# A change to a kernel

A Trainium2 kernel in Tile. Each change is traced through the code before it is run; then its result is given, and at the end why.

## The inputs

From the reference program:

~~~python
D_MODEL = 1024
BATCH = 1
SEQ = 2048
DEPTH = 1
GRID_W = 64
CTX_LEN = 256
N_HEADS = 8
N_KV_HEADS = 2
HEAD_DIM = 64
KV_GROUP = N_HEADS // N_KV_HEADS
ATTN_WIDTH = N_HEADS * HEAD_DIM
KV_WIDTH = N_KV_HEADS * HEAD_DIM
WINDOW = 128
BLOCK = 128
ROPE_THETA = 10000.0
POOL_WINDOWS = (2, 4, 8, 16)
N_POOL_GROUPS = 4
POOL_WIDTH = D_MODEL - ATTN_WIDTH
POOL_GROUP_DIM = POOL_WIDTH // N_POOL_GROUPS
MIX_WIDTH = ATTN_WIDTH + POOL_WIDTH
IN_COLS = ATTN_WIDTH + 2 * KV_WIDTH + POOL_WIDTH
N_EXPERTS = 64
TOP_K = 8
N_EXPERT_GROUPS = 8
EXPERTS_PER_GROUP = N_EXPERTS // N_EXPERT_GROUPS
TOPK_GROUPS = 4
D_EXPERT = 256
D_SHARED = 256
ROUTED_SCALE = 2.5
EXPERT_BLOCK = 128
EPS = 1e-6
kernel_name = "hybrid_window_gqa_pool_moe_dit_layer"
F32 = jnp.float32
_drawn_inputs = setup_inputs
def setup_inputs(seed: int = 0) -> dict:
    key = jax.random.key(seed)
    ks = jax.random.split(key, 24)
    D, L = D_MODEL, DEPTH
    def nrm(k, shape, scale):
        return jax.random.normal(k, shape, F32) * scale
    return {
        "x": nrm(ks[0], (BATCH, SEQ, D), 1.0),
        "c": nrm(ks[1], (BATCH, D), 1.0),
        "ctx": nrm(ks[2], (BATCH, CTX_LEN, D), 1.0),
        "c_ctx": nrm(ks[3], (D,), 1.0),
        "w_ada": nrm(ks[4], (L, D, 6 * D), 0.5 * D ** -0.5),
        "b_ada": nrm(ks[5], (L, 6 * D), 0.02),
        "norm1_g": 1.0 + nrm(ks[6], (L, D), 0.05),
        "norm2_g": 1.0 + nrm(ks[7], (L, D), 0.05),
        "w_in": nrm(ks[8], (L, D, IN_COLS), D ** -0.5),
        "attn_sink": nrm(ks[9], (L, N_HEADS), 0.5),
        "pool_w": nrm(ks[10], (L, N_POOL_GROUPS, POOL_GROUP_DIM, POOL_GROUP_DIM), POOL_GROUP_DIM ** -0.5),
        "pool_scale": 1.0 + nrm(ks[11], (L, POOL_WIDTH), 0.1),
        "w_out": nrm(ks[12], (L, MIX_WIDTH, D), MIX_WIDTH ** -0.5),
        "w_router": nrm(ks[13], (L, D, N_EXPERTS), D ** -0.5),
        "router_bias": nrm(ks[14], (L, N_EXPERTS), 0.01),
        "w_gate": nrm(ks[15], (L, N_EXPERTS, D, D_EXPERT), D ** -0.5),
        "w_up": nrm(ks[16], (L, N_EXPERTS, D, D_EXPERT), D ** -0.5),
        "w_down": nrm(ks[17], (L, N_EXPERTS, D_EXPERT, D), D_EXPERT ** -0.5),
        "ws_gate": nrm(ks[18], (L, D, D_SHARED), D ** -0.5),
        "ws_up": nrm(ks[19], (L, D, D_SHARED), D ** -0.5),
        "ws_down": nrm(ks[20], (L, D_SHARED, D), D_SHARED ** -0.5),
        "final_g": 1.0 + nrm(ks[21], (D,), 0.05),
    }
def setup_inputs(seed=0):
    import zlib
    import numpy as np
    out = dict(_drawn_inputs(seed))
    spreads = {}
    factors = {'attn_sink': 8.0}
    for name, (base, spread) in spreads.items():
        noise = np.random.default_rng([zlib.crc32(name.encode()), seed]).standard_normal(out[name].shape)
        drawn = base * np.exp(spread * noise) if base else spread * noise
        out[name] = __import__('jax').numpy.asarray(drawn.astype(out[name].dtype))
    for name, factor in factors.items():
        out[name] = (out[name] * factor).astype(out[name].dtype)
    return out
~~~

## The kernel

This version passes the check below. Parts that the changes do not touch are left out, as marked.

~~~python
import functools
from contextlib import ExitStack
import numpy as np
import concourse.bass as bass
import concourse.tile as tile
from concourse import mybir
from concourse._compat import with_exitstack
F32 = mybir.dt.float32
F32R = mybir.dt.float32r
BF = mybir.dt.bfloat16
I32 = mybir.dt.int32
AF = mybir.ActivationFunctionType
OP = mybir.AluOpType
AX = mybir.AxisListType
PSUM = bass.MemoryType.PSUM
DRAM = bass.MemoryType.DRAM
P = 128
D = 1024
S = 2048
NT = S // P
CTX = 256
NH = 8
NKV = 2
HD = 64
QW = NH * HD
KW = NKV * HD
ZW = 1280
NE = 64
DE = 256
EPS = 1e-6
BIG = 1.0e30
WINDOWS = (2, 4, 8, 16)
SROWS = S + P
CAPS = [640, 640, 560, 512, 512, 480, 448, 432, 432, 416, 384, 384, 384, 384, 368, 368,
        352, 352, 336, 336, 336, 320, 320, 304, 304, 304, 288, 288, 288, 288] + [256] * 28 + [128] * 6
SH0 = 2
def shape_constants():
    f = np.float32
    rows = np.repeat(np.arange(S // 64), 64).astype(f)
    cols = np.tile(np.arange(64), S // 64).astype(f)
    inv = (f(10000.0) ** (-np.arange(16, dtype=f) / f(16))).astype(f)
    ar = rows[:, None] * inv[None]
    ac = cols[:, None] * inv[None]
# ... lines 44 to 57 left out
    before = np.broadcast_to((g[None, :] < g[:, None]).astype(f).reshape(1, 64), (P, 64))
# ... lines 59 to 67 left out
C_ID, C_TRI, C_EDGE = 0, 128, 256
C_EB = C_EDGE + 64
C_BEF = C_EB + NE
C_W = C_BEF + 64
C_ECOL = C_W
C_ITEM = C_ECOL + 68
C_MASK = C_ITEM + 192
def bcast(ap, n=P):
    return bass.AP(tensor=ap.tensor, offset=ap.offset, ap=[[0, n]] + [list(a) for a in ap.ap[1:]])
@with_exitstack
def layer(ctx: ExitStack, tc, a, rope, cpack, out, stop=99):
    nc = tc.nc
    V, G, A, T, SY = nc.vector, nc.gpsimd, nc.scalar, nc.tensor, nc.sync
    x = a["x"][0]
    dp = ctx.enter_context(tc.tile_pool(name="dscr", bufs=1, space=DRAM))
    MODS = dp.tile([2, 6 * D], F32, name="MODS")
    Qd = dp.tile([NT, P, NH * P], F32, name="Qd")
    Kd = dp.tile([P, 2, NKV, CTX + S], F32, name="Kd")
    Vd = dp.tile([CTX + S, NKV * P], F32, name="Vd")
    Dd = dp.tile([P, 2, 4, S], F32, name="Dd")
    WOd = dp.tile([P, 2, 8, D], F32, name="WOd")
    X2 = dp.tile([SROWS, D], F32, name="X2")
    ACC = dp.tile([SROWS, D], F32, name="ACC")
    TAB = dp.tile([NE * S, 2], F32, name="TAB")
    XT = dp.tile([NT, P, D], F32, name="XT")
    const = ctx.enter_context(tc.tile_pool(name="const", bufs=1))
    cst = const.tile([P, C_W], F32, name="cst")
    SY.dma_start(cst, cpack[:, :C_W])
    ident = cst[:, C_ID:C_ID + P]
    tri = const.tile([P, P], BF, name="tri")
    V.tensor_copy(tri, cst[:, C_TRI:C_TRI + P])
    onesb = const.tile([P, P], BF, name="onesb")
    V.memset(onesb, 1.0)
    tok = const.tile([P, NT], I32, name="tok")
    G.iota(tok, pattern=[[P, NT]], base=0, channel_multiplier=1)
    pays = const.tile([P, NT, 8, 2], F32, name="pays")
    V.tensor_copy(pays[:, :, :, 0].bitcast(I32), tok[:, :, None].to_broadcast([P, NT, 8]))
    zt = const.tile([P, 32], F32, name="zt")
    V.memset(zt, 0.0)
    dmy = const.tile([P, 1], I32, name="dmy")
    G.iota(dmy, pattern=[[0, 1]], base=S, channel_multiplier=1)
    V.tensor_copy(zt.rearrange("p (b t) -> p b t", t=2)[:, :, 0].bitcast(I32), dmy.to_broadcast([P, 16]))
    nsink = const.tile([P, NH], F32, name="nsink")
    def init_tables(pool):
        zero = pool.tile([P, D], F32, name="raw")
        G.memset(zero, 0.0)
        wait_for(SY.dma_start(X2[S:SROWS, :], zero), tail["w_in"])
        wait_for(SY.dma_start(ACC[S:SROWS, :], zero), tail["w_in"])
        SY.dma_start(nsink, bcast(a["attn_sink"]))
        V.tensor_scalar(nsink, nsink, -1.0, None, op0=OP.mult)
        wait_for(SY.dma_start(TAB.rearrange("(e p b) t -> p e (b t)", e=NE, p=P),
                              zt[:, None, :].to_broadcast([P, NE, 32])), tail["w_in"])
    def split(hi, lo, src, E=V):
        return (A.activation(hi, src, AF.Copy),
                E.tensor_tensor(lo, src, hi.bitcast(F32), op=OP.subtract))
    def mm3(ps, lh, ll, rh, rl, first=True, last=True):
        T.matmul(ps, lh, rh, start=first, stop=False)
        T.matmul(ps, lh, rl, start=False, stop=False)
        T.matmul(ps, ll, rh, start=False, stop=last)
    def rstd_of(pool, ssq, tag=""):
        n = ssq.shape[1]
        v = pool.tile([P, n], F32, name="rv" + tag)
        V.tensor_scalar(v, ssq, 1.0 / D, EPS, op0=OP.mult, op1=OP.add)
        t = pool.tile([P, n], I32, name="rt" + tag)
        V.tensor_scalar(t, v.bitcast(I32), 1, None, op0=OP.logical_shift_right)
        y = pool.tile([P, n], F32, name="ry" + tag)
        V.tensor_scalar(y.bitcast(I32), t, -1.0, float(0x5F3759DF), op0=OP.mult, op1=OP.add)
        h = pool.tile([P, n], F32, name="rh" + tag)
        V.tensor_scalar(h, v, -0.5, None, op0=OP.mult)
        w = pool.tile([P, n], F32, name="rw" + tag)
        for _ in range(3):
            if n == 1:
                V.scalar_tensor_tensor(w, y, h, y, op0=OP.mult, op1=OP.mult)
            else:
                V.tensor_tensor(w, y, h, op=OP.mult)
                V.tensor_tensor(w, w, y, op=OP.mult)
            V.scalar_tensor_tensor(y, w, 1.5, y, op0=OP.add, op1=OP.mult)
        return y
    tail = {}
    def queue_after(later, earlier):
        tc.add_manual_dep(later.ins, earlier.ins.name, mybir.DependencyInfo(
            mybir.DependencyClass.NoSync, mybir.DependencyReason.DATA), reason="order of issue")
    def wait_for(later, earlier):
        tc.add_manual_dep(later.ins, earlier.ins.name, mybir.DependencyInfo(
            mybir.DependencyClass.Sync, mybir.DependencyReason.DATA), reason="room on the queues")
    def norm_mod(pool, small, xt, am, bm, name, E=G, store=None, bufs=1):
        h = pool.tile([P, D], F32, name=name, bufs=bufs)
        ssq = small.tile([P, 1], F32, name="ssq")
        tail["square"] = A.activation(h, xt, AF.Square, accum_out=ssq)
        if store is not None:
            store[0].dma_start(store[1], xt)
        r = rstd_of(small, ssq)
        V.scalar_tensor_tensor(h, xt, r, am, op0=OP.mult, op1=OP.mult)
        E.tensor_tensor(h, h, bm, op=OP.add)
        return h
    with ExitStack() as ph:
        wp = ph.enter_context(tc.tile_pool(name="p_w", bufs=1))
        hp = ph.enter_context(tc.tile_pool(name="p_h", bufs=1))
        qp = ph.enter_context(tc.tile_pool(name="p_pool", bufs=1))
        sp = ph.enter_context(tc.tile_pool(name="p_s", bufs=1))
        small = ph.enter_context(tc.tile_pool(name="p_small", bufs=2))
        pq = ph.enter_context(tc.tile_pool(name="p_q", bufs=2, space=PSUM))
        pt = ph.enter_context(tc.tile_pool(name="p_t", bufs=3, space=PSUM))
        pm = ph.enter_context(tc.tile_pool(name="p_m", bufs=1, space=PSUM))
        cs = sp.tile([P, 2, 8], F32, name="cs")
        craw = sp.tile([P, 2, 8], F32, name="craw")
        SY.dma_start(craw[:, 0, :], a["c"].rearrange("o (p j) -> p (o j)", j=8))
        SY.dma_start(craw[:, 1, :], a["c_ctx"].rearrange("(p j) -> p j", j=8))
        A.activation(cs, craw, AF.Exp, scale=-1.0)
        V.tensor_scalar(cs, cs, 1.0, None, op0=OP.add)
        V.reciprocal(cs, cs)
        V.tensor_tensor(cs, cs, craw, op=OP.mult)
        wada = a["w_ada"][0].rearrange("(p j) n -> p j n", j=8)
        wih = wp.tile([P, 8, ZW], F32R, name="wih")
        wil = wp.tile([P, 8, ZW], F32R, name="wil")
        am = hp.tile([P, D], F32, name="am")
        bm = hp.tile([P, D], F32, name="bm")
        def load_x(src):
            xt = hp.tile([P, D], F32, name="xt", bufs=2)
            SY.dma_start(xt, src)
            return xt
        def token_tile(xt, am_, bm_, E=G):
            h = norm_mod(hp, small, xt, am_, bm_, "h", E)
            hh, hl = [], []
            for u in range(2):
                ps = pt.tile([P, 4, P], F32, name="tr")
                for k in range(4):
                    T.transpose(ps[:, k, :], h[:, (4 * u + k) * P:(4 * u + k + 1) * P], ident)
                hi = hp.tile([P, 4, P], F32R, name="hh", bufs=4)
                lo = sp.tile([P, 4, P], F32R, name="hl", bufs=4)
                split(hi, lo, ps)
                hh += [hi[:, k] for k in range(4)]
                hl += [lo[:, k] for k in range(4)]
            return hh, hl
        def store_kv(ps_k, ps_v, t0, rp):
            kr = sp.tile([P, NKV, 2, HD], F32, name="kr")
            vo = sp.tile([P, NKV, 2, HD], F32R, name="vo", bufs=2)
# ... lines 205 to 212 left out
            ps = pt.tile([P, 4, P], F32, name="tr")
            for v in range(NKV):
                T.transpose(ps[:, v, :], kr[:, v].rearrange("p a b -> p (a b)"), ident)
            ko = sp.tile([P, 2, NKV, P], F32R, name="ko", bufs=2)
            split(ko[:, 0], ko[:, 1], ps[:, :NKV, :])
            SY.dma_start(Kd[:, :, :, t0:t0 + P], ko.bitcast(F32))
        with tc.tile_pool(name="p_early", bufs=1, side="right") as ep:
            amc = ep.tile([P, D], F32, name="amc")
            bmc = ep.tile([P, D], F32, name="bmc")
            ng = bmc
            cs4 = sp.tile([P, 4, 8], F32R, name="cs4")
            split(cs4[:, 0:2], cs4[:, 2:4], cs)
            both = sp.tile([4, 2], F32, name="both")
            V.tensor_tensor(both, ident[0:4, 0:2], ident[0:4, 2:4], op=OP.add)
            bas = {}
            for m in (1, 0):
                bas[m] = sp.tile([P, NH * P], F32, name="qo", bufs=2)[0:4]
                V.memset(bas[m], 0.0)
            for m, n in enumerate((2, 3, 0, 1)):
                sl = slice(n * 512, (n + 1) * 512)
                c0 = 0 if m % 2 else 640
                ps = pq.tile([P, 1024], F32, name="qkv")
                for j0 in range(0, 8, 2):
                    wa = ep.tile([P, 2, 512], F32, name="wa", bufs=6)
# ... lines 237 to 247 left out
                mr = hp.tile([P, 512], F32, name="hh", bufs=4)[0:4]
                V.tensor_tensor(mr, ps[:4, :512], bas[n // 2][:, (n % 2) * 512:(n % 2) * 512 + 512], op=OP.add)
                half = slice((n % 2) * 512, (n % 2) * 512 + 512)
                for r in range(2):
                    pb = pt.tile([P, 512], F32, name="tr")
# ... lines 253 to 259 left out
            for c0, c1 in ((512, ZW), (0, 512)):
                for k in range(8):
                    wr = ep.tile([P, 2, 512], F32, name="wa", bufs=6).rearrange("p a b -> p (a b)")[:, :c1 - c0]
                    tail["w_in"] = SY.dma_start(wr, a["w_in"][0, k * P:(k + 1) * P, c0:c1])
                    split(wih[:, k, c0:c1], wil[:, k, c0:c1], wr, G if k % 3 == 1 else V)
            for i in range(2):
                hh, hl = tok_c
                ps = pq.tile([P, 1024], F32, name="qkv")
# ... lines 268 to 273 left out
        with tc.tile_pool(name="p_late", bufs=1, reuse_waits="tile", side="right") as lp:
            pT = {}
            g1 = lp.tile([P, D], F32, name="g1")
            pwT = lp.tile([P, 4, P], F32, name="pwT")
            onesf = lp.tile([P, P], F32, name="onesf")
            V.memset(onesf, 1.0)
            def mods_late(n):
                sl = slice(n * 512, (n + 1) * 512)
                acc = lp.tile([P, 512], F32, name="macc")
                for j0 in range(0, 8, 2):
                    wa = lp.tile([P, 2, 512], F32, name="wa", bufs=2)
# ... lines 285 to 291 left out
                ps = pm.tile([P, 512], F32, name="pp")
                T.matmul(ps, onesf, acc, start=True, stop=True)
                ba = lp.tile([P, 512], F32, name="bab")
# ... lines 295 to 297 left out
                else:
# ... lines 299 to 301 left out
                    if n in (8, 9):
                        n2 = lp.tile([P, 512], F32, name="macc")[0:1]
# ... lines 304 to 306 left out
            def wout_prep(k):
                raw = lp.tile([P, D], F32, name="raw")
# ... lines 309 to 311 left out
                else:
                    for n in range(2):
                        ps = pm.tile([P, 512], F32, name="pp")
# ... lines 315 to 317 left out
                hi = lp.tile([P, D], F32R, name="whi")
                lo = lp.tile([P, D], F32R, name="wlo")
# ... lines 320 to 322 left out
            def fold_prep():
                pw = lp.tile([P, 4, P], F32, name="raw")
                SY.dma_start(pw, a["pool_w"][0].rearrange("g c d -> c g d"))
                psc = lp.tile([P, 4], F32, name="psc")
                SY.dma_start(psc, a["pool_scale"][0].rearrange("(g c) -> c g", g=4))
                tw = pt.tile([P, 4, P], F32, name="tr")
                for g in range(4):
                    T.transpose(tw[:, g, :], pw[:, g, :], ident)
                V.tensor_tensor(pwT, tw, psc[:, :, None].to_broadcast([P, 4, P]), op=OP.mult)
            def chunk(ch):
                if ch < 7:
                    return max(256 * ch - 8, 0), 256 * ch + 248, pT[ch][:, :, :272], 8 if ch else 16
                if ch == 7:
                    return 1784, 1912, pT[7][:, :, :144], 8
                return 1912, S, pT[7][:, :, 128:], 8
            def pool_sums(ch):
                E = V if ch == 8 else G
                lo, hi, src, o = chunk(ch)
                ln = src.shape[2]
                pw[ch] = qp.tile([P, 4, 280], F32, name="pw", bufs=1)
                for g in range(4):
                    cur = src[:, g, :]
                    for lev in range(g + 1):
                        sh = 1 << lev
                        nx = pw[ch][:, g, :] if lev == g else qp.tile([P, 288], F32, name="ps%d" % (lev % 2))
# ... lines 348 to 357 left out
            def pool_diff(ch):
# ... lines 359 to 361 left out
                for h in range(2):
                    do = qp.tile([P, 2, 2, 264], F32R, name="do", bufs=2)
                    d = qp.tile([P, 2, 264], F32, name="dd")
# ... lines 365 to 377 left out
            for i in range(NT):
                rp = sp.tile([P, 2, 2, 2, 16], F32, name="rp", bufs=2)
                SY.dma_start(rp, rope[i * P:(i + 1) * P, :])
                hh, hl = nxt
                ps = pq.tile([P, 1024], F32, name="qkv")
# ... lines 383 to 385 left out
                pp = pm.tile([P, 512], F32, name="pp")
# ... lines 387 to 391 left out
                t1 = sp.tile([P, 10, 64], F32, name="t1")
                t2 = sp.tile([P, 10, 64], F32, name="t2")
# ... lines 394 to 400 left out
                qr = sp.tile([P, QW], F32, name="qr")
# ... lines 402 to 405 left out
                tq = pt.tile([P, 4, P], F32, name="tr")
                for k in range(4):
                    T.transpose(tq[:, k, :], qr[:, k * P:(k + 1) * P], ident)
                qo = sp.tile([P, NH, P], F32R, name="qo", bufs=2)
# ... lines 410 to 416 left out
                pr = sp.tile([P, 512], F32, name="pr")
                A.activation(pr, pp, AF.Copy)
                tp = pt.tile([P, 4, P], F32, name="tr")
# ... lines 420 to 422 left out
                if u == 0:
                    pT[ch] = qp.tile([P, 4, 280 if ch == 7 else 272], F32, name="pT", bufs=2)
# ... lines 425 to 447 left out
    def route(i, h2, idt, hT, wr, rb, small, pst, psm, tag):
        for u in range(2):
            tp = pst.tile([P, 4, P], h2.dtype, name="tr")
# ... lines 451 to 454 left out
        pl = psm.tile([P, 512], F32, name=tag)
        for k in range(8):
            T.matmul(pl[:, :NE], hT[:, k, :], wr[:, k, :], start=(k == 0), stop=(k == 7))
        sc = small.tile([P, NE], F32, name="sc")
        A.activation(sc, pl[:, :NE], AF.Exp, scale=-1.0)
        V.tensor_scalar(sc, sc, 1.0, None, op0=OP.add)
        V.reciprocal(sc, sc)
        bi = small.tile([P, NE], F32, name="bi")
        V.tensor_tensor(bi, sc, rb, op=OP.add)
        gm = small.tile([P, 8, 8], F32, name="gm")
        for g in range(8):
            V.max(gm[:, g, :], bi[:, 8 * g:8 * g + 8])
        gs = small.tile([P, 8], F32, name="gs")
# ... lines 468 to 470 left out
        eq = small.tile([P, 8, 8], F32, name="eq")
        V.tensor_tensor(eq, gj, gi, op=OP.is_equal)
        V.tensor_tensor(eq, eq, cst[:, C_BEF:C_BEF + 64].rearrange("p (a b) -> p a b", a=8), op=OP.mult)
        V.tensor_tensor(gm, gj, gi, op=OP.is_gt)
        V.tensor_tensor(gm, gm, eq, op=OP.add)
        rk = small.tile([P, 8], F32, name="rk")
        V.tensor_reduce(rk, gm, op=OP.add, axis=AX.X)
# ... lines 478 to 480 left out
        t8 = small.tile([P, 8], F32, name="t8")
        V.max(t8, bi)
        rp = small.tile([P, NE], F32, name="rpl")
        V.match_replace(out=rp, in_to_replace=t8, in_values=bi, imm_value=-2 * BIG)
        sel = small.tile([P, NE], BF, name="sel")
        V.tensor_tensor(sel, rp, bi, op=OP.not_equal)
        gt = small.tile([P, NE], F32, name="gt")
        sm = small.tile([P, 1], F32, name="sm")
        V.scalar_tensor_tensor(gt, sc, 1.0, sel, op0=OP.mult, op1=OP.mult, accum_out=sm)
        V.reciprocal(sm, sm)
        V.tensor_scalar(gt, gt, sm, 2.5, op0=OP.mult, op1=OP.mult)
        return sel, gt
    def dispatch(i, sel, gt, cum, small, psm, tag):
        pp = psm.tile([P, 512], F32, name=tag)
# ... lines 495 to 497 left out
        ncum = small.tile([P, NE], BF, name="cum", bufs=2)
# ... lines 499 to 502 left out
        pi = small.tile([P, NE], I32, name="pi")
        V.tensor_copy(pi, pp[:, :NE])
        plo = small.tile([P, NE], I32, name="plo", bufs=1)
        V.tensor_scalar(plo, pi, 127, 4, op0=OP.bitwise_and, op1=OP.logical_shift_left)
        V.tensor_scalar(pi, pi, 7, None, op0=OP.logical_shift_right)
        ad = small.tile([P, NE], F32, name="ad")
        V.tensor_tensor(ad, pi, plo, op=OP.add)
        V.tensor_tensor(ad, ad, cst[:, C_EB:C_EB + NE], op=OP.add)
        V.tensor_tensor(ad, ad, sel, op=OP.mult)
        s8 = small.tile([P, 8], F32, name="s8")
        V.max(s8, ad)
        si = small.tile([P, 8], I32, name="si")
        V.tensor_scalar(si, s8, -1.0, None, op0=OP.add)
        pay = pays[:, i]
        jk = small.tile([P, NE], F32, name="jk", bufs=1)
        for k in range(8):
            V.scalar_tensor_tensor(jk, ad, s8[:, k:k + 1], gt, op0=OP.is_equal, op1=OP.mult,
                                   accum_out=pay[:, k, 1:2])
        for k in range(8):
            st = G.indirect_dma_start(out=TAB, in_=pay[:, k, :], in_offset=None,
                                      out_offset=bass.IndirectOffsetOnAxis(ap=si[:, k:k + 1], axis=0))
            tc.declare_no_dep(st.ins, group="tab", reason="every entry has a slot of its own")
            tc.add_to_no_dep_group("tab", st.ins)
        return ncum
    with ExitStack() as ph:
        ep = ph.enter_context(tc.tile_pool(name="a_e", bufs=1, reuse_waits="tile", side="right"))
        vp_ = ph.enter_context(tc.tile_pool(name="a_vw", bufs=1, reuse_waits="tile", side="right"))
        es_ = ph.enter_context(tc.tile_pool(name="a_es", bufs=1, reuse_waits="tile", side="right"))
        ev = ph.enter_context(tc.tile_pool(name="a_ev", bufs=1, reuse_waits="tile", side="right"))
        np_ = ph.enter_context(tc.tile_pool(name="a_nm", bufs=2, reuse_waits="tile"))
        tp_ = ph.enter_context(tc.tile_pool(name="a_th", bufs=1, reuse_waits="tile"))
        wps = [ph.enter_context(tc.tile_pool(name="a_w%d" % n, bufs=1, reuse_waits="tile")) for n in range(2)]
        vp = ph.enter_context(tc.tile_pool(name="a_v", bufs=1, reuse_waits="tile"))
        lp = ph.enter_context(tc.tile_pool(name="a_l", bufs=1, reuse_waits="tile"))
        small = ph.enter_context(tc.tile_pool(name="a_small", bufs=2, reuse_waits="tile"))
        pss = ph.enter_context(tc.tile_pool(name="a_ss", bufs=2, space=PSUM, reuse_waits="tile"))
        pst = ph.enter_context(tc.tile_pool(name="a_t", bufs=2, space=PSUM, reuse_waits="tile"))
        psm = ph.enter_context(tc.tile_pool(name="a_m", bufs=2, space=PSUM, reuse_waits="tile"))
        mask = ep.tile([P, 9 * P], F32, name="mask")
        SY.dma_start(mask, cpack[:, C_MASK:C_MASK + 9 * P])
        kc = ep.tile([P, 2, NKV, CTX], F32R, name="kc")
        G.dma_start(kc, Kd[:, :, :, :CTX])
        am = ev.tile([P, D], F32, name="am2")
        SY.dma_start(am, bcast(MODS[0:1, 4 * D:5 * D]))
        bm = ev.tile([P, D], F32, name="bm2")
        SY.dma_start(bm, bcast(MODS[0:1, 3 * D:4 * D]))
        wo = [[wps[n].tile([P, 8, 512], F32R, name="wo%s" % m) for m in "hl"] for n in range(2)]
        wr = tp_.tile([P, 8, NE], F32, name="wrt")
        rb = tp_.tile([P, NE], F32, name="rb")
        cum = None
        def span(i):
            return max(i - 1, 0), min(i + 2, NT)
        def load_qk(i):
            l0, l1 = span(i)
            nl = (l1 - l0) * P
            qs = ep.tile([P, NH, P], F32R, name="qs", bufs=2)
            G.dma_start(qs, Qd[i].rearrange("p (h t) -> p h t", h=NH))
            kw = ep.tile([P, 2, NKV, 3 * P], F32R, name="kw", bufs=2)
            G.dma_start(kw[:, :, :, :nl], Kd[:, :, :, CTX + l0 * P:CTX + l1 * P])
            live[i] = {"qk": (qs, kw, nl)}
        def load_v(i):
            l0, l1 = span(i)
            vw = vp_.tile([P, 3, NKV, P], F32R, name="vw", bufs=2)
            G.dma_start(vw[:, :l1 - l0],
                        Vd[CTX + l0 * P:CTX + l1 * P].rearrange("(b p) (v d) -> p b v d", p=P, v=NKV))
            live[i]["v"] = vw
        def load_dx(i):
            dw = vp.tile([P, 2, 4, P], F32R, name="dw", bufs=2)
            G.dma_start(dw, Dd[:, :, :, i * P:(i + 1) * P])
            xt = lp.tile([P, D], F32, name="xt", bufs=2)
            SY.dma_start(xt, x[i * P:(i + 1) * P, :])
            live[i]["dx"] = (dw, xt)
        live = {}
        load_qk(0)
        vc = vp_.tile([P, 2, NKV, P], F32R, name="vc")
# ... lines 578 to 580 left out
        def scores(i, kv):
# ... lines 582 to 585 left out
            nm = np_.tile([P, 4], F32, name="nm")
            den = np_.tile([P, 4], F32, name="den")
            pr = []
            for j in range(4):
                h = 4 * kv + j
                ss = pss.tile([P, 1024], F32, name="ss")
# ... lines 592 to 595 left out
                pj = es_.tile([P, 5 * P], F32, name="pj", bufs=11)
# ... lines 597 to 602 left out
            es = np_.tile([P, 4], F32, name="es")
# ... lines 604 to 610 left out
        def values(i, kv):
            vw, nl = live[i]["v"], live[i]["qk"][2]
            if kv == 0:
                live[i]["at"] = (vp.tile([P, 4, P], F32R, name="ath", bufs=2),
                                 vp.tile([P, 4, P], F32R, name="atl", bufs=2))
# ... lines 616 to 618 left out
            pv = psm.tile([P, 4, P], F32, name="mm")
            for b in range(nkb):
                tp = pst.tile([P, 4, P], F32, name="tr")
                for j in range(4):
                    T.transpose(tp[:, j, :], pr[j][:, b * P:(b + 1) * P], ident)
                th = tp_.tile([P, 4, P], F32R, name="th", bufs=5)
                tl = tp_.tile([P, 4, P], F32R, name="tl", bufs=5)
# ... lines 626 to 629 left out
            lo = tp_.tile([64, 4, P], F32, name="pvl", bufs=2)
            A.activation(lo, pv[64:128], AF.Copy)
            af = tp_.tile([P, 2, P], F32, name="af", bufs=2)
# ... lines 633 to 635 left out
        def project(i, n):
# ... lines 637 to 639 left out
            po = psm.tile([P, 512], F32, name="mm")
# ... lines 641 to 644 left out
            tail["add"] = V.tensor_tensor(xt[:, sl], po, xt[:, sl], op=OP.add)
# ... lines 646 to 651 left out
        def routed(i):
            hT = tp_.tile([P, 8, P], F32, name="hT")
            h2 = live.pop(i)["h2"]
            return route(i, h2, ident, hT, wr, rb, small, pst, psm, "mm")
        scores(0, 0)
        for u in (1, 0):
            for n in range(2):
                for m in range(2):
                    wo_in = G.dma_start(wo[n][m][:, 4 * u:4 * u + 4],
                                        WOd[:, m, 4 * u:4 * u + 4, n * 512:n * 512 + 512])
                    wait_for(wo_in, tail["q"])
        SY.dma_start(wr, a["w_router"][0].rearrange("(k p) e -> p k e", p=P))
        SY.dma_start(rb, bcast(a["router_bias"]))
# ... lines 665 to 688 left out
        cumc = const.tile([P, NE], BF, name="cumc")
# ... lines 690 to 693 left out
    with ExitStack() as ph:
        rawp = ExitStack()
        rp_ = rawp.enter_context(tc.tile_pool(name="m_raw", bufs=1, reuse_waits="tile", side="right"))
        wp = ph.enter_context(tc.tile_pool(name="m_w", bufs=1, reuse_waits="tile"))
        xp = ph.enter_context(tc.tile_pool(name="m_x", bufs=1, reuse_waits="tile"))
        wp2 = ph.enter_context(tc.tile_pool(name="m_w2", bufs=1, reuse_waits="tile"))
        yp = ph.enter_context(tc.tile_pool(name="m_y", bufs=1, reuse_waits="tile"))
        gp = ph.enter_context(tc.tile_pool(name="m_g", bufs=1, reuse_waits="tile"))
        small = ph.enter_context(tc.tile_pool(name="m_small", bufs=3, reuse_waits="tile"))
        psg = ph.enter_context(tc.tile_pool(name="m_pg", bufs=3, space=PSUM, reuse_waits="tile"))
        pst = ph.enter_context(tc.tile_pool(name="m_pt", bufs=2, space=PSUM, reuse_waits="tile"))
        psy = ph.enter_context(tc.tile_pool(name="m_py", bufs=3, space=PSUM, reuse_waits="tile"))
        last = []
        g2 = small.tile([P, D], F32, name="g2", bufs=1)
        identr = small.tile([P, P], F32R, name="identr", bufs=1)
        V.tensor_copy(identr, ident)
        def raw_weights(g_src, u_src, d_src):
            raws = []
            for src in (g_src, u_src):
                r = rp_.tile([P, 8, DE], F32, name="raw", bufs=3)
                SY.dma_start(r, src)
                raws.append(r)
            r = rp_.tile([P, 2, D], F32, name="raw", bufs=3)
            last[:] = [SY.dma_start(r, d_src)]
            raws.append(r)
            return raws
        def split_weights(raws, ins=None):
            gu = []
            for f in range(2):
                hi, lo = (lambda t: (t[:, 0], t[:, 1]))(wp.tile([P, 2, 8, 2, P], F32R, name="gu", bufs=3))
                for u in range(2):
                    two = split(hi[:, :, u], lo[:, :, u], raws[u][:, :, f * P:(f + 1) * P])
                    if ins is not None:
                        ins.append(two)
                gu.append((hi, lo))
            return gu
        def split_down(raws):
            wd = []
            for f in range(2):
                if len(raws) > 3:
                    V.tensor_tensor(raws[2][:, f], raws[2][:, f], g2, op=OP.mult)
                hi = wp2.tile([P, D], F32R, name="wdh", bufs=3)
                lo = wp2.tile([P, D], F32R, name="wdl", bufs=3)
                split(hi, lo, raws[2][:, f])
                wd.append((hi, lo))
            return wd
        def fetch(rows, load):
            xs = []
            for b in range(0, rows, P):
                r = min(P, rows - b)
                xg = gp.tile([P, D], F32R, name="xg", bufs=5)
                xs.append((xg, b, r, load(xg.bitcast(F32), b, r)))
            return xs
        lastx = []
        def transpose_x(xs):
            rows = sum(r for _, _, r, _ in xs)
            parts = []
            for name in ("xh", "xl"):
                if rows <= 256:
                    t = xp.tile([P, 8, 256], F32R, name=name, bufs=3)
                    parts.append([t[:, :4], t[:, 4:]])
                else:
                    parts.append([xp.tile([P, 4, 512], F32R, name=name, bufs=3) for _ in range(2)])
            xh, xl = parts
            def step(xg, b, r, done, u):
                tp = xg.bitcast(F32).rearrange("p (k t) -> p k t", k=8)[:, 4 * u:4 * u + 4, :]
                if not done:
                    tr = pst.tile([P, 4, P], F32R, name="tr")
                    for k in range(4):
                        T.transpose(tr[:, k, :r], xg[:r, (4 * u + k) * P:(4 * u + k + 1) * P], identr[:r, :r])
                    tp = tr.bitcast(F32)[:, :, :r]
                lastx[:] = [split(xh[u][:, :, b:b + r], xl[u][:, :, b:b + r], tp)[1]]
            return (xh, xl), [functools.partial(step, *x, u) for x in xs for u in range(2)]
        def ffn1(rows, xh, xl, gu, steps=()):
            steps = list(steps)
            each = -(-len(steps) // 4)
            def some():
                for _ in range(min(each, len(steps))):
                    steps.pop(0)()
            hh = [yp.tile([P, 512], F32R, name="fhh", bufs=4) for _ in range(2)]
            hl = [yp.tile([P, 512], F32R, name="fhl", bufs=4) for _ in range(2)]
            if rows >= 256:
                for f in range(2):
                    pg = psg.tile([P, 512], F32, name="g")
                    pu = psg.tile([P, 512], F32, name="g")
# ... lines 779 to 783 left out
                    sg = yp.tile([P, 512], F32, name="sg", bufs=2)
# ... lines 785 to 787 left out
            else:
                for b in range(0, rows, P):
                    r = min(P, rows - b)
                    pg = psg.tile([P, 2, 2, P], F32, name="g")
# ... lines 792 to 795 left out
                    sg = yp.tile([P, 512], F32, name="sg", bufs=2)
# ... lines 797 to 799 left out
                    tp = pst.tile([P, 4, P], F32, name="tr")
# ... lines 801 to 807 left out
        def ffn2(rows, hh, hl, wd, put):
            for b in range(0, rows, P):
                r = min(P, rows - b)
                y = [None]
                for n in range(2):
                    py = psy.tile([P, 512], F32, name="y")
                    for f in range(2):
                        mm3(py[:r], hh[f][:, b:b + r], hl[f][:, b:b + r], wd[f][0][:, n * 512:(n + 1) * 512],
                            wd[f][1][:, n * 512:(n + 1) * 512], f == 0, f == 1)
                    put(b, r, n, py, y)
        def units(rows):
            if rows <= 512:
                return [(0, rows)]
            w = 256 if rows <= 640 else 384
            return [(0, w), (w, rows - w)]
        TV = TAB.rearrange("(e p b) t -> e p (b t)", e=NE, p=P)
        def gather(xg, idx):
            G.indirect_dma_start(out=xg, out_offset=None, in_=X2,
                                 in_offset=bass.IndirectOffsetOnAxis(ap=idx, axis=0))
        def scatter(y, idx):
            G.indirect_dma_start(out=ACC, out_offset=bass.IndirectOffsetOnAxis(ap=idx, axis=0),
                                 in_=y, in_offset=None, compute_op=OP.add)
        def shared_raw():
            return raw_weights(a["ws_gate"][0].rearrange("(c p) f -> p c f", p=P),
                               a["ws_up"][0].rearrange("(c p) f -> p c f", p=P),
                               a["ws_down"][0].rearrange("(c p) f -> p c f", p=P)) + ["scale"]
        def shared_unit(o):
            def load(xg, b, r):
                SY.dma_start(xg, XT[(o + b) // P])
                return True
            return load
# ... lines 839 to 887 left out
        def shared_put(o):
            def put(b, r, n, py, y):
                if n == 0:
                    y[0] = yp.tile([P, D], F32, name="yo", bufs=2)
                A.activation(y[0][:, n * 512:(n + 1) * 512], py, AF.Copy)
                if n == 1:
                    scatter(y[0], tok[:, (o + b) // P:(o + b) // P + 1])
            return put
        eo_k = const.tile([1, NE], I32, name="eok")
        nov = const.tile([1, 1], I32, name="nov")
        ovt = const.tile([1, 2, 192], I32, name="ovt")
        THR = dp.tile([P, 192], F32, name="THR")
        def sort_experts(sp, cum):
            ec = sp.tile([NE, 68 + 192], F32, name="ec")
            SY.dma_start(ec, cpack[:NE, C_ECOL:C_ECOL + 260])
            item = ec[:, 68:]
            pc = psy.tile([P, 512], F32, name="y")
            T.matmul(pc[:NE, :NE], onesb[:, :NE], cum, start=True, stop=True)
            pc2 = psy.tile([P, 512], F32, name="y")
            T.matmul(pc2[:NE, 0:1], cum, onesb[:, 0:1], start=True, stop=True)
            cv = sp.tile([NE, 2], F32, name="cv")
            V.tensor_copy(cv[:, 0:1], pc2[:NE, 0:1])
            V.tensor_copy(cv[:, 1:2], ec[:, 64:65])
            eq = sp.tile([NE, NE], F32, name="meq")
            V.scalar_tensor_tensor(eq, pc[:NE, :NE], cv[:, 0:1], ec[:, :NE], op0=OP.is_equal, op1=OP.mult)
            rank = sp.tile([NE, 1], F32, name="rank")
            oh = sp.tile([NE, NE], F32, name="oh")
            V.scalar_tensor_tensor(oh, pc[:NE, :NE], cv[:, 0:1], eq, op0=OP.is_gt, op1=OP.add, accum_out=rank)
            V.tensor_scalar(oh, item[:, :NE], rank, None, op0=OP.is_equal)
            po = psy.tile([P, 512], F32, name="y")
            T.matmul(po[:1, :NE], ec[:, 64:65], oh, start=True, stop=True)
            eo = sp.tile([1, NE], I32, name="eo")
            V.tensor_copy(eo, po[:1, :NE])
            ps = psy.tile([P, 512], F32, name="y")
            T.matmul(ps[:NE, 0:2], oh, cv, start=True, stop=True)
            cj = sp.tile([NE, 2], F32, name="cj")
            V.tensor_copy(cj, ps[:NE, 0:2])
            nb = sp.tile([NE, 1], I32, name="nb")
            V.tensor_scalar(nb, cj[:, 0:1], 127.0, None, op0=OP.add)
            V.tensor_scalar(nb, nb, 7, None, op0=OP.logical_shift_right)
            nv = sp.tile([NE, 1], F32, name="nv")
            V.tensor_tensor(nv, nb, ec[:, 66:67], op=OP.subtract)
            ov = sp.tile([NE, 1], F32, name="ov")
            V.scalar_tensor_tensor(ov, cj[:, 0:1], ec[:, 65:66], nv, op0=OP.is_gt, op1=OP.mult)
            ovb = sp.tile([NE, 1], BF, name="ovb")
            V.tensor_copy(ovb, ov)
            pv = psy.tile([P, 512], F32, name="y")
            T.matmul(pv[:NE, 0:1], tri[:NE, :NE], ovb, start=True, stop=True)
            T.matmul(pv[:NE, 1:2], onesb[:NE, :NE], ovb, start=True, stop=True)
            st = sp.tile([NE, 2], F32, name="st")
            V.tensor_copy(st, pv[:NE, 0:2])
            V.tensor_copy(nov, st[0:1, 1:2])
            en = sp.tile([NE, 1], F32, name="en")
            V.tensor_tensor(en, st[:, 0:1], ov, op=OP.add)
            aw = sp.tile([NE, 192], F32, name="aw")
            V.tensor_scalar(aw, item, st[:, 0:1], None, op0=OP.is_ge)
            V.scalar_tensor_tensor(aw, item, en, aw, op0=OP.is_lt, op1=OP.mult)
            vals = sp.tile([NE, 2], F32, name="vals")
            V.tensor_tensor(vals[:, 0:1], ec[:, 66:67], st[:, 0:1], op=OP.subtract)
            V.scalar_tensor_tensor(vals[:, 1:2], vals[:, 0:1], -float(P), ec[:, 65:66], op0=OP.mult, op1=OP.add)
            pe = psy.tile([P, 512], F32, name="y")
            T.matmul(pe[:1, 0:192], cj[:, 1:2], aw, start=True, stop=True)
            V.tensor_copy(ovt[:, 0, :], pe[:1, 0:192])
            pb = psy.tile([P, 512], F32, name="y")
            T.matmul(pb[:1, 0:192], vals[:, 0:1], aw, start=True, stop=True)
            V.tensor_tensor(ovt[:, 1, :], pb[:1, 0:192], item[0:1], op=OP.add)
            thw = sp.tile([NE, P], F32, name="thw")
            V.tensor_copy(thw, vals[:, 1:2].to_broadcast([NE, P]))
            pth = psy.tile([P, 512], F32, name="y")
            T.matmul(pth[:, 0:192], thw, aw, start=True, stop=True)
            itb = sp.tile([P, 192], F32, name="itb")
# ... lines 959 to 962 left out
        rt = ExitStack()
        late = {}
        def between(part):
            if part == 0:
                rp = rt.enter_context(tc.tile_pool(name="m_route", bufs=1, reuse_waits="tile"))
                wr = yp.tile([P, 8, NE], F32, name="fhh", bufs=4)
                SY.dma_start(wr, a["w_router"][0].rearrange("(k p) e -> p k e", p=P))
                rb = rp.tile([P, NE], F32, name="rb")
# ... lines 971 to 973 left out
            if part == 2:
                with tc.tile_pool(name="m_sort", bufs=1, reuse_waits="tile") as sp:
# ... lines 976 to 979 left out
            h2 = gp.tile([P, D], F32R, name="xg", bufs=5)
            SY.dma_start(h2.bitcast(F32), X2[i * P:(i + 1) * P, :])
            hT = yp.tile([P, D], F32, name="yo", bufs=2).rearrange("p (k t) -> p k t", k=8)
            sel = route(i, h2, identr, hT, wr, rb, rp, pst, psy, "y")
            late["cum"] = dispatch(i, *sel, late["cum"], rp, psy, "y")
            if part == 1:
                cumf = const.tile([P, NE], BF, name="cumc2")
# ... lines 987 to 989 left out
        def expert_of(j):
            with tc.issue_after(last[0].ins) if last else ExitStack():
                return SY.value_load(eo_k[0:1, j:j + 1], min_val=0, max_val=NE - 1)
        tabs = {}
        def table(n):
            if n < len(order):
                nb = -(-CAPS[order[n]] // P)
                tabs[n] = small.tile([P, 5, 2], F32, name="tb", bufs=8)
                last[:] = [SY.dma_start(tabs[n][:, :nb], TV[bass.ds(expert_of(order[n]), 1)]
                                        .rearrange("o p b -> p (o b)")[:, :2 * nb])]
        def slot(n, j):
            def raw():
                if n == 0:
                    for m in range(3):
                        table(m)
                e = expert_of(j)
                r = raw_weights(wgu[0][bass.ds(e, 1)].rearrange("o (c p) f -> p (o c) f", p=P),
                                wgu[1][bass.ds(e, 1)].rearrange("o (c p) f -> p (o c) f", p=P),
                                a["w_down"][0][bass.ds(e, 1)].rearrange("o (c p) f -> p (o c) f", p=P))
                table(n + 3)
                return r
            us = []
            for o, w in units(CAPS[j]):
                def load(xg, b, r, o=o, n_=n):
                    gather(xg[:r], tabs[n_][:r, (o + b) // P, 0:1].bitcast(I32))
                def put(b, r, n, py, y, o=o, n_=n):
                    q = (o + b) // P
                    gate = tabs[n_][:r, q, 1:2]
                    if n == 0:
                        y[0] = yp.tile([P, D], F32, name="yo", bufs=2)
                    sl = slice(n * 512, (n + 1) * 512)
                    V.scalar_tensor_tensor(y[0][:r, sl], py[:r], gate, g2[:r, sl], op0=OP.mult, op1=OP.mult)
                    if n == 1:
                        scatter(y[0][:r], tabs[n_][:r, q, 0:1].bitcast(I32))
# ... lines 1024 to 1028 left out
        def overflow(sp):
            n_ov = nc.values_load(nov[0:1, 0:1], min_val=0, max_val=192)
            with tc.For_i(0, n_ov, 1) as it:
                e = SY.value_load(ovt[0:1, 0, bass.ds(it, 1)], min_val=0, max_val=NE - 1)
                q = SY.value_load(ovt[0:1, 1, bass.ds(it, 1)], min_val=0, max_val=15)
                tb = sp.tile([P, 2], F32, name="otb")
                SY.dma_start(tb, TV[bass.ds(e, 1)].rearrange("o p (b t) -> p (o b) t", t=2)[:, bass.ds(q, 1), :]
                             .rearrange("p b t -> p (b t)"))
                th = sp.tile([P, 1], F32, name="oth")
                SY.dma_start(th, THR[:, bass.ds(it, 1)])
                pid = sp.tile([P, 2], F32, name="opid")
# ... lines 1040 to 1042 left out
                rows = sp.tile([P, 2], F32, name="orow")
# ... lines 1044 to 1049 left out
                idx = sp.tile([P, 1], I32, name="oidx")
                V.tensor_copy(idx, rows[:, 0:1])
                V.tensor_tensor(rows[:, 1:2], tb[:, 1:2], pid[:, 1:2], op=OP.mult)
                xg = sp.tile([P, D], F32, name="oxg")
                gather(xg, idx[:, 0:1])
                xT = sp.tile([P, 8, P], F32, name="oxT")
                for u in range(2):
                    tp = pst.tile([P, 4, P], F32, name="tr")
# ... lines 1058 to 1060 left out
                pg = psg.tile([P, 512], F32, name="g")
                for u in range(2):
                    wg = sp.tile([P, 8, DE], F32, name="owg")
# ... lines 1064 to 1067 left out
                wd = sp.tile([P, 2, D], F32, name="owg")
                SY.dma_start(wd, a["w_down"][0][bass.ds(e, 1)].rearrange("o (c p) f -> p (o c) f", p=P))
                sg = sp.tile([P, DE], F32, name="osg")
                A.activation(sg, pg[:, :DE], AF.Silu)
                V.tensor_tensor(sg, pg[:, DE:], sg, op=OP.mult)
                tp = pst.tile([P, 4, P], F32, name="tr")
                for f in range(2):
                    T.transpose(tp[:, f, :], sg[:, f * P:(f + 1) * P], ident)
                hT_ = sp.tile([P, 2, P], F32, name="ohT")
                V.tensor_copy(hT_, tp[:, :2])
                yo = sp.tile([P, D], F32, name="oyo")
                for n in range(2):
                    py = psy.tile([P, 512], F32, name="y")
# ... lines 1081 to 1087 left out
        def final_load(t, ac=None):
            if ac is None:
                ac = fin["p"].tile([P, D], F32, name="ac", bufs=4)
            SY.dma_start(ac, ACC[t * P:(t + 1) * P, :])
            return ac
        def final_norm(t0, acs):
            n = len(acs)
            ssq = small.tile([P, 2], F32, name="ssq2", bufs=2)
            for k, ac in enumerate(acs):
                sq = fin["p"].tile([P, D], F32, name="sq")
                A.activation(sq, ac, AF.Square, accum_out=ssq[:, k:k + 1])
            r = rstd_of(small, ssq[:, :n], "2" if n == 2 else "")
            for k, ac in enumerate(acs):
                V.scalar_tensor_tensor(ac, ac, r[:, k:k + 1], fin["g"], op0=OP.mult, op1=OP.mult)
                SY.dma_start(out[0, (t0 + k) * P:(t0 + k + 1) * P, :], ac)
        def early_put(b, r, n, py, y):
            if b == 0 and n == 0:
                fin["y"] = wp.tile([P, 4, D], F32, name="gu", bufs=3)
            A.activation(fin["y"][:, b // P, n * 512:(n + 1) * 512], py, AF.Copy)
# ... lines 1107 to 1121 left out
        def at(n, total, ask=False):
# ... lines 1123 to 1125 left out
            if u == 1:
                rawp.close()
                with tc.tile_pool(name="o_s", bufs=1, side="right") as sp:
                    overflow(sp)
                fin["p"] = ph.enter_context(tc.tile_pool(name="f_s", bufs=1, reuse_waits="tile", side="right"))
                fin["g"] = fin["p"].tile([P, D], F32, name="fg")
                SY.dma_start(fin["g"], bcast(a["final_g"].rearrange("(o d) -> o d", o=1)))
                for t in range(0, 4 * SH0, 2):
                    final_norm(t, [final_load(t), final_load(t + 1)])
                    if t == 2:
                        room = [yp.tile([P, D], F32, name="yo", bufs=2) for _ in range(2)]
                        room += [wp2.tile([P, D], F32, name=t, bufs=3) for t in ("wdh", "wdl")]
# ... lines 1138 to 1146 left out
_INS = ["x", "c", "ctx", "c_ctx", "w_ada", "b_ada", "norm1_g", "norm2_g", "w_in", "attn_sink", "pool_w",
        "pool_scale", "w_out", "w_router", "router_bias", "w_gate", "w_up", "w_down", "ws_gate", "ws_up",
        "ws_down", "final_g"]
def kernel(**inputs):
# ... lines 1151 to 1156 left out
    for name, arr in named:
        arrays[f"in_{name}_dram"] = arr
        aps[name] = nc.dram_tensor(f"in_{name}_dram", arr.shape, mybir.dt.from_np(arr.dtype),
                                   kind="ExternalInput").ap()
    out = nc.dram_tensor("out_0_dram", (1, S, D), F32, kind="ExternalOutput").ap()
# ... lines 1162 to 1166 left out
~~~

## The check

Each version is built for the chip and then run in the instruction-level simulator with its race detector on. The run must end, and the outputs must be finite and agree with the reference within bounds. A version can fail by a data race, a semaphore race, a deadlock, NaN or inf, wrong values, a read of memory that it has not written, or a refusal by the build. The simulator fills memory that was never written with NaN and refuses most reads of bytes that still belong to an earlier tile. Tile gives a tile its slot at its first write; tiles of one tag take their slots in the order in which the code first writes them, while other ready work may be reordered; a deadlock over slots is found when the kernel is built.

## Change 1, to the kernel above

~~~diff
--- before.py
+++ after.py
@@ -125,23 +125,8 @@
         T.matmul(ps, lh, rl, start=False, stop=False)
         T.matmul(ps, ll, rh, start=False, stop=last)
     def rstd_of(pool, ssq, tag=""):
-        n = ssq.shape[1]
-        v = pool.tile([P, n], F32, name="rv" + tag)
-        V.tensor_scalar(v, ssq, 1.0 / D, EPS, op0=OP.mult, op1=OP.add)
-        t = pool.tile([P, n], I32, name="rt" + tag)
-        V.tensor_scalar(t, v.bitcast(I32), 1, None, op0=OP.logical_shift_right)
-        y = pool.tile([P, n], F32, name="ry" + tag)
-        V.tensor_scalar(y.bitcast(I32), t, -1.0, float(0x5F3759DF), op0=OP.mult, op1=OP.add)
-        h = pool.tile([P, n], F32, name="rh" + tag)
-        V.tensor_scalar(h, v, -0.5, None, op0=OP.mult)
-        w = pool.tile([P, n], F32, name="rw" + tag)
-        for _ in range(3):
-            if n == 1:
-                V.scalar_tensor_tensor(w, y, h, y, op0=OP.mult, op1=OP.mult)
-            else:
-                V.tensor_tensor(w, y, h, op=OP.mult)
-                V.tensor_tensor(w, w, y, op=OP.mult)
-            V.scalar_tensor_tensor(y, w, 1.5, y, op0=OP.add, op1=OP.mult)
+        y = pool.tile([P, ssq.shape[1]], F32, name="ry" + tag)
+        G.tensor_scalar(y, ssq, EPS, -0.5, op0=OP.add, op1=OP.pow)
         return y
     tail = {}
     def queue_after(later, earlier):
@@ -153,7 +138,7 @@
     def norm_mod(pool, small, xt, am, bm, name, E=G, store=None, bufs=1):
         h = pool.tile([P, D], F32, name=name, bufs=bufs)
         ssq = small.tile([P, 1], F32, name="ssq")
-        tail["square"] = A.activation(h, xt, AF.Square, accum_out=ssq)
+        tail["square"] = A.activation(h, xt, AF.Square, scale=D ** -0.5, accum_out=ssq)
         if store is not None:
             store[0].dma_start(store[1], xt)
         r = rstd_of(small, ssq)
@@ -455,11 +440,11 @@
         pl = psm.tile([P, 512], F32, name=tag)
         for k in range(8):
             T.matmul(pl[:, :NE], hT[:, k, :], wr[:, k, :], start=(k == 0), stop=(k == 7))
-        sc = small.tile([P, NE], F32, name="sc")
+        sc = small.tile([P, NE], F32, name="sc", bufs=1)
         A.activation(sc, pl[:, :NE], AF.Exp, scale=-1.0)
         V.tensor_scalar(sc, sc, 1.0, None, op0=OP.add)
         V.reciprocal(sc, sc)
-        bi = small.tile([P, NE], F32, name="bi")
+        bi = small.tile([P, NE], F32, name="bi", bufs=1)
         V.tensor_tensor(bi, sc, rb, op=OP.add)
         gm = small.tile([P, 8, 8], F32, name="gm")
         for g in range(8):
@@ -480,7 +465,7 @@
                         rk[:, :, None].to_broadcast([P, 8, 8]), op=OP.add)
         t8 = small.tile([P, 8], F32, name="t8")
         V.max(t8, bi)
-        rp = small.tile([P, NE], F32, name="rpl")
+        rp = small.tile([P, NE], F32, name="rpl", bufs=1)
         V.match_replace(out=rp, in_to_replace=t8, in_values=bi, imm_value=-2 * BIG)
         sel = small.tile([P, NE], BF, name="sel")
         V.tensor_tensor(sel, rp, bi, op=OP.not_equal)
@@ -514,10 +499,12 @@
         si = small.tile([P, 8], I32, name="si")
         V.tensor_scalar(si, s8, -1.0, None, op0=OP.add)
         pay = pays[:, i]
-        jk = small.tile([P, NE], F32, name="jk", bufs=1)
-        for k in range(8):
-            V.scalar_tensor_tensor(jk, ad, s8[:, k:k + 1], gt, op0=OP.is_equal, op1=OP.mult,
-                                   accum_out=pay[:, k, 1:2])
+        for k in range(0, 8, 4):
+            jk = small.tile([P, 4, NE], F32, name="jk", bufs=1)
+            V.tensor_tensor(jk, ad[:, None, :].to_broadcast([P, 4, NE]),
+                            s8[:, k:k + 4, None].to_broadcast([P, 4, NE]), op=OP.is_equal)
+            V.tensor_tensor(jk, jk, gt[:, None, :].to_broadcast([P, 4, NE]), op=OP.mult)
+            V.tensor_reduce(pay[:, k:k + 4, 1], jk, op=OP.add, axis=AX.X)
         for k in range(8):
             st = G.indirect_dma_start(out=TAB, in_=pay[:, k, :], in_offset=None,
                                       out_offset=bass.IndirectOffsetOnAxis(ap=si[:, k:k + 1], axis=0))
@@ -1095,7 +1082,7 @@
             ssq = small.tile([P, 2], F32, name="ssq2", bufs=2)
             for k, ac in enumerate(acs):
                 sq = fin["p"].tile([P, D], F32, name="sq")
-                A.activation(sq, ac, AF.Square, accum_out=ssq[:, k:k + 1])
+                A.activation(sq, ac, AF.Square, scale=D ** -0.5, accum_out=ssq[:, k:k + 1])
             r = rstd_of(small, ssq[:, :n], "2" if n == 2 else "")
             for k, ac in enumerate(acs):
                 V.scalar_tensor_tensor(ac, ac, r[:, k:k + 1], fin["g"], op0=OP.mult, op1=OP.mult)
~~~

### Trace

1. Hunks in order.
 - `rstd_of`: five tags (`rv`, `rt`, `ry`, `rh`, `rw`) become one, `ry`. One GpSimd `tensor_scalar` (add EPS, pow -0.5) replaces the Vector chain.
 - `norm_mod`: the Square takes `scale=D ** -0.5`, with accumulator `ssq`.
 - `route`: `sc`, `bi` and `rpl` get `bufs=1`.
 - `dispatch`: `jk` grows from [P,64] to [P,4,64]. Eight fused ops become two trips of compare, multiply and reduce into `pay[:, k:k+4, 1]`.
 - `final_norm`: the same scale on its Square. No semaphore or PSUM bank is named in any hunk.

2. Arithmetic of the norm. The old form was sum(x²)·(1/D)+EPS, then an inverse square root by Newton steps. ScalarE computes func(scale·in + bias), so each term is now (x·D^-0.5)². D = 1024 gives 0.03125, a power of two, so the product is exact, and the accumulated sum is the mean square. Then (mean+1e-6)^-0.5 is the same quantity. The 1/D factor is applied once, because the new `rstd_of` has none.

3. Does every caller of `rstd_of` supply a mean? The printed callers are `norm_mod` (`r = rstd_of(small, ssq)`) and `final_norm` (`rstd_of(small, ssq[:, :n], ...)`). Both have the new scale. A direct caller in the omitted lines of `project` or `final_put` would be off by a factor of 32. Those lines are not shown, and nothing printed points to one.

4. Operands of the GpSimd op. `ssq` is a tile of `small`, in SBUF in both callers, and `y` comes from that same `small`. GpSimd cannot access PSUM, and no PSUM operand appears. Shapes are [P,1] with [P,1], or [P,2] with [P,2]; in the n=1 case of `final_norm` only the first column is read, and it is written. The scalars are immediates, both dtypes are F32, and the argument mean+EPS is positive, so pow makes no NaN. The Trainium skill does not say which ALU ops GpSimd accepts, so pow there keeps a small build risk.

5. Ordering of the new crossing. ScalarE writes `ssq`, GpSimd reads it and writes `y`, and Vector reads `y` in `V.scalar_tensor_tensor(h, xt, r, am, ...)`. All are tracked tile accesses, so each edge gets a semaphore. The GPSIMD page of the Trainium skill warns of stale reads between cores when consecutive Pool instructions cross partitions. Here each partition reads only its own `ssq`, and the following Pool add `E.tensor_tensor(h, h, bm)` reads `h`, which Vector wrote after reading `y`. That chain closes the question.

6. Could the extra Pool op form a cycle? For one token tile the chain is Square (A), pow (G), multiply (V), add (G). The pow precedes the add in both code and data. `ry` has two slots in `p_small` and `a_small` and three in `m_small`. A slot is freed by the multiplies, which need only `xt` or `ac`, `am` or `fg`, and `y`. Nothing later is needed to free it. Manual edges on `tail["square"]` in omitted lines cannot be checked, but the Square still comes before the pow.

7. `sc`, `bi` and `rpl` with one slot. `sc` is first written by `A.activation(sc, pl[:, :NE], AF.Exp...)` and last read by the `gt` product. `bi` is last read at `V.tensor_tensor(sel, rp, bi, op=OP.not_equal)`, as is `rpl`. `route` returns only `sel, gt`. On the first trip the slot is free. On a middle trip i the Exp waits for the `gt` op of i-1, which depends only on work of i-1. The last trip is alike. While the Exp waits, its `pl` bank stays held, but the op it waits on needs no later bank. The printed lines show no cycle. In `m_route` the pool already has `bufs=1`, so nothing changes there.

8. `jk` trips. At k=0, `ad[:, None, :]` and `s8[:, 0:4, None]` broadcast to [P,4,64], and the output is [P,4,64] F32. The multiply is in place with identical patterns. `tensor_reduce` on X gives [P,4] into `pay[:, 0:4, 1]`, elements two apart. At k=4 a new `jk` waits for the reduce of k=0, an earlier op on Vector, and `pay[:, 4:8, 1]` is filled. All eight gates are written before the scatters read `pay[:, k, :]`, and column 0 keeps the token numbers. All operands start at partition 0, so the different-quadrant hang does not arise.

9. Values of the gates. `ad` is multiplied by `sel`, so unselected entries are 0, and `si` is s8 minus 1, so selected entries are at least 1. Each slot address is distinct, so exactly one of 64 compares is 1.0. The sum is that gate plus zeros, exact in F32. Old and new agree.

10. Space in the attention phase. `jk` goes from 256 to 1024 bytes: +768. `sc`, `bi` and `rpl` each lose one 256-byte slot: -768. Four `r*` tags fewer make it smaller still.

11. Space in the expert phase, where `m_route` saves nothing.
 - `m_raw` 24576, `m_w` 49152, `m_x` 49152, `m_w2` 24576, `m_y` 28672, `m_g` 20480: 196608.
 - `m_small` before: g2 4096, identr 512, tb 8·64 = 512, ssq2 64, r tags 10·3·32 = 960: 6144.
 - `const`: about 5664. `m_route` before: about 3392 from printed tiles.
 
 The sum is 211808 against about 208 KiB. After, `jk` adds 768 and the removed tags take 4·2·3·32 = 768 away if both tag sets are used, so the total is unchanged. With one tag set used, the total before starts 480 lower and the net growth is 384, still under the limit. Small tiles in omitted lines are common to both versions; the growth is zero where both norms run.

12. Weighing. The riskiest new access is the GpSimd pow reading `ssq`, closed by the tracked chain of step 5, with its scale closed by the `scale=D ** -0.5` on both printed Squares. Remaining doubt lies in pow on GpSimd, an unseen caller, and the tight space. The forecast is that the version passes.

Verdict before the run: it passes the check (chance of passing: 88 in 100).

### Result

The version was refused by the build.

~~~text
AssertionError: tensor_scalar on nc.gpsimd: op0=add and op1=pow must each be one of bypass, add, subtract, mult, max, min, is_equal, is_gt, is_ge, is_le, is_lt, the Pool engine's TENSOR_SCALAR op set (neuron-cc: NCC_IXCG966 "Instruction engine check failed (Pool)"; a bit-vector op pair is a Vector-engine-only form there, NCC_IBIR766). not_equal and the bit-vector ops run on nc.vector.tensor_scalar; divide, pow, mod and abs_max on neither engine's tensor_scalar
  line 243, in layer: nxt = token_tile(load_x(x[0:P, :]), am, bm, V)
  line 175, in token_tile: h = norm_mod(hp, small, xt, am_, bm_, "h", E)
  line 144, in norm_mod: r = rstd_of(small, ssq)
  line 129, in rstd_of: G.tensor_scalar(y, ssq, EPS, -0.5, op0=OP.add, op1=OP.pow)
~~~

## Trying a fix

The message refuses `G.tensor_scalar(y, ssq, EPS, -0.5, op0=OP.add, op1=OP.pow)` in `rstd_of`: `add` is in the Pool set, `pow` is not, and the message says that `pow` runs on neither engine's `tensor_scalar`. Step 4 left this as a small build risk. The build reached the line at the first `token_tile`; `final_norm` would reach it later by the same helper. Moving the op to Vector therefore does not help. A repair has to supply (mean+EPS)^-0.5 with accepted ops, without a second 1/D, since both printed Squares now carry `scale=D ** -0.5`. The old Vector seed and three Newton steps do so in the shared helper. Shifting into `y` and scaling `v` in place spares the tags `rt` and `rh`.

~~~diff
--- before.py
+++ after.py
@@ -126,6 +126,19 @@
         T.matmul(ps, ll, rh, start=False, stop=last)
     def rstd_of(pool, ssq, tag=""):
-        y = pool.tile([P, ssq.shape[1]], F32, name="ry" + tag)
-        G.tensor_scalar(y, ssq, EPS, -0.5, op0=OP.add, op1=OP.pow)
+        n = ssq.shape[1]
+        v = pool.tile([P, n], F32, name="rv" + tag)
+        V.tensor_scalar(v, ssq, EPS, None, op0=OP.add)
+        y = pool.tile([P, n], F32, name="ry" + tag)
+        V.tensor_scalar(y.bitcast(I32), v.bitcast(I32), 1, None, op0=OP.logical_shift_right)
+        V.tensor_scalar(y.bitcast(I32), y.bitcast(I32), -1.0, float(0x5F3759DF), op0=OP.mult, op1=OP.add)
+        V.tensor_scalar(v, v, -0.5, None, op0=OP.mult)
+        w = pool.tile([P, n], F32, name="rw" + tag)
+        for _ in range(3):
+            if n == 1:
+                V.scalar_tensor_tensor(w, y, v, y, op0=OP.mult, op1=OP.mult)
+            else:
+                V.tensor_tensor(w, y, v, op=OP.mult)
+                V.tensor_tensor(w, w, y, op=OP.mult)
+            V.scalar_tensor_tensor(y, w, 1.5, y, op0=OP.add, op1=OP.mult)
         return y
     tail = {}
~~~

No `pow` is left, and every op and dtype of the chain stood in the passing kernel. The seed reads `v` before the in-place product replaces it. Space is the new risk: with both tag sets the expert phase saves 2·2·3·32 = 384 bytes against 768 for `jk`, so step 11's 211808 becomes 212192, under about 212,800. With one set it is 211904. The new `jk` trips have not yet been built, which leaves some doubt. Chance of passing: 88 in 100.

The patched version passed the check.

The check passed, so the refusal is gone and nothing it hid fails. The patch cures the fault, though the patched version was not run on a chip. It gives up the single GpSimd op for the norm and brings back two of the four removed tags, `rv` and `rw`. The scaled Squares, the one-slot tags and the `jk` trips stay, none proven alone. The pass does not confirm the exact space totals.

## Why change 1 failed

The deciding rule is that each engine's `tensor_scalar` accepts only its own set of ops, and the builder tests both op fields when the instruction is built. Shapes, memory and ordering play no part in it. Before the change, `rstd_of` was within the rule: its `tensor_scalar` calls were on Vector and used only multiply, add and a shift.

On a chip. The build refuses this version, so no program exists and nothing reaches a chip.

The trace in hindsight. Step 4 met the deciding place and left it open: pow there "keeps a small build risk". It checked memory, shape, dtype and the sign of the argument, but could not confirm that the op is in the engine's set, and step 12 then forecast a pass. The printed code offered a warning: none of the printed lines of the passing kernel uses `OP.pow` or calls `G.tensor_scalar`, and `rstd_of` went to the length of a bit shift, `float(0x5F3759DF)` and three Newton rounds on Vector. The open question deserved far more weight than "small".

The tag arithmetic of step 11 holds: one set of removed tags saves 4·3·32 = 384 and two sets save 768, against +768 for `jk`. Its sum leaves out the pool `m_sort`, whose printed tiles are larger than the 3392 bytes of `m_route`. The patched version saves less than the change did and still fits, so no space fault is involved.

To carry over. When a change gives a `tensor_scalar` a new op or a new engine, check `op0` and `op1` each against what the builder accepts for that engine and instruction. `pow` is accepted neither on GpSimd's `tensor_scalar` nor on Vector's.
